# Completion signalling for the feed-forward down projection, the mixer output projection and the gate projections: increments attached to the matmuls and the waits renumbered

A Trainium2 kernel in raw Bass, reviewed for correctness before it was run.

## The reference

~~~python
import math
import jax, jax.numpy as jnp
from jax import lax
import numpy as np
import jax
import jax.numpy as jnp
D_MODEL = 1024
BATCH = 1
SEQ = 256
DEPTH = 1
N_META = 16
BLOCK = 128
D_FF = 2816
EPS = 1e-6
NEG_INF = -1e30
MLA_HEADS = 8
MLA_Q_RANK = 256
MLA_KV_RANK = 128
MLA_NOPE_DIM = 64
MLA_ROPE_DIM = 32
MLA_QK_DIM = MLA_NOPE_DIM + MLA_ROPE_DIM
MLA_V_DIM = 64
ROPE_THETA = 10000.0
FOX_HEADS = 8
FOX_HEAD_DIM = 64
D_MIX = MLA_HEADS * MLA_V_DIM + FOX_HEADS * FOX_HEAD_DIM
IN_SPLITS = (MLA_Q_RANK, MLA_KV_RANK, MLA_ROPE_DIM, 3 * FOX_HEADS * FOX_HEAD_DIM, FOX_HEADS)
D_IN = sum(IN_SPLITS)
def rms_norm(x, g):
    xf = x.astype(jnp.float32)
    y = xf * lax.rsqrt(jnp.mean(xf * xf, axis=-1, keepdims=True) + EPS)
    return (y * g.astype(jnp.float32)).astype(x.dtype)
def swiglu(x, w_gate, w_up, w_down):
    return (jax.nn.silu(x @ w_gate) * (x @ w_up)) @ w_down
def rope(x, pos):
    half = x.shape[-1] // 2
    inv_freq = 1.0 / (ROPE_THETA ** (jnp.arange(half, dtype=jnp.float32) / half))
    ang = pos.astype(jnp.float32)[:, None] * inv_freq[None, :]
    cos = jnp.cos(ang)[None, :, None, :].astype(x.dtype)
    sin = jnp.sin(ang)[None, :, None, :].astype(x.dtype)
    x1, x2 = x[..., :half], x[..., half:]
    return jnp.concatenate([x1 * cos - x2 * sin, x2 * cos + x1 * sin], axis=-1)
def block_causal_attention(q, k, v, scale, key_valid, cum=None):
    L = q.shape[1]
    outs = []
    for i in range(L // BLOCK):
        q0, q1 = i * BLOCK, (i + 1) * BLOCK
        s = jnp.einsum('bqhd,bkhd->bhqk', q[:, q0:q1], k[:, :q1],
                       preferred_element_type=jnp.float32) * scale
        if cum is not None:
            cq = jnp.transpose(cum[:, q0:q1], (0, 2, 1))[:, :, :, None]
            ck = jnp.transpose(cum[:, :q1], (0, 2, 1))[:, :, None, :]
            s = s + (cq - ck)
        q_pos = q0 + jnp.arange(BLOCK)
        k_pos = jnp.arange(q1)
        mask = (k_pos[None, :] <= q_pos[:, None]) & key_valid[None, :q1]
        s = jnp.where(mask[None, None], s, NEG_INF)
        p = jax.nn.softmax(s, axis=-1).astype(v.dtype)
        outs.append(jnp.einsum('bhqk,bkhd->bqhd', p, v[:, :q1]))
    return jnp.concatenate(outs, axis=1)
def hybrid_mixer(u, pos, key_valid, w_in, g_cq, w_uq, g_ckv, w_ukv, g_q_mla, g_k_mla,
                 b_forget, g_q_fox, g_k_fox, w_out):
    B, L, _ = u.shape
    proj = u @ w_in
    offs = [int(o) for o in np.cumsum(IN_SPLITS)[:-1]]
    c_q, c_kv, k_pe, fox_qkv, f_logit = jnp.split(proj, offs, axis=-1)
    q = (rms_norm(c_q, g_cq) @ w_uq).reshape(B, L, MLA_HEADS, MLA_QK_DIM)
    q = rms_norm(q, g_q_mla)
    q = jnp.concatenate([q[..., :MLA_NOPE_DIM], rope(q[..., MLA_NOPE_DIM:], pos)], axis=-1)
    kv = (rms_norm(c_kv, g_ckv) @ w_ukv).reshape(B, L, MLA_HEADS, MLA_NOPE_DIM + MLA_V_DIM)
    k_nope, v = kv[..., :MLA_NOPE_DIM], kv[..., MLA_NOPE_DIM:]
    k_pe_b = jnp.broadcast_to(k_pe[:, :, None, :], (B, L, MLA_HEADS, MLA_ROPE_DIM))
    k = rms_norm(jnp.concatenate([k_nope, k_pe_b], axis=-1), g_k_mla)
    k = jnp.concatenate([k[..., :MLA_NOPE_DIM], rope(k[..., MLA_NOPE_DIM:], pos)], axis=-1)
    o_mla = block_causal_attention(q, k, v, 1.0 / math.sqrt(MLA_QK_DIM), key_valid)
    fq, fk, fv = jnp.split(fox_qkv.reshape(B, L, 3, FOX_HEADS, FOX_HEAD_DIM), 3, axis=2)
    fq = rms_norm(fq[:, :, 0], g_q_fox)
    fk = rms_norm(fk[:, :, 0], g_k_fox)
    fv = fv[:, :, 0]
    log_f = jax.nn.log_sigmoid(f_logit.astype(jnp.float32) + b_forget.astype(jnp.float32))
    cum = jnp.cumsum(log_f, axis=1)
    o_fox = block_causal_attention(fq, fk, fv, 1.0 / math.sqrt(FOX_HEAD_DIM), key_valid, cum)
    o = jnp.concatenate([o_mla.reshape(B, L, MLA_HEADS * MLA_V_DIM),
                         o_fox.reshape(B, L, FOX_HEADS * FOX_HEAD_DIM)], axis=-1)
    return o @ w_out
def first_inputs(seed: int = 0) -> dict:
    key = jax.random.key(seed)
    ks = jax.random.split(key, 24)
    f32 = jnp.float32
    def nrm(k, shape, fan_in):
        return jax.random.normal(k, shape, f32) * (fan_in ** -0.5)
    def gain(k, n):
        return 1.0 + 0.02 * jax.random.normal(k, (DEPTH, n), f32)
    return {
        "x": jax.random.normal(ks[0], (BATCH, SEQ, D_MODEL), f32),
        "meta_tokens": jax.random.normal(ks[1], (N_META, D_MODEL), f32),
        "g_ffn1": gain(ks[2], D_MODEL),
        "w1_gate": nrm(ks[3], (DEPTH, D_MODEL, D_FF), D_MODEL),
        "w1_up": nrm(ks[4], (DEPTH, D_MODEL, D_FF), D_MODEL),
        "w1_down": nrm(ks[5], (DEPTH, D_FF, D_MODEL), D_FF),
        "g_mix": gain(ks[6], D_MODEL),
        "w_in": nrm(ks[7], (DEPTH, D_MODEL, D_IN), D_MODEL),
        "g_cq": gain(ks[8], MLA_Q_RANK),
        "w_uq": nrm(ks[9], (DEPTH, MLA_Q_RANK, MLA_HEADS * MLA_QK_DIM), MLA_Q_RANK),
        "g_ckv": gain(ks[10], MLA_KV_RANK),
        "w_ukv": nrm(ks[11], (DEPTH, MLA_KV_RANK, MLA_HEADS * (MLA_NOPE_DIM + MLA_V_DIM)), MLA_KV_RANK),
        "g_q_mla": gain(ks[12], MLA_QK_DIM),
        "g_k_mla": gain(ks[13], MLA_QK_DIM),
        "b_forget": jax.random.uniform(ks[14], (DEPTH, FOX_HEADS), f32, 1.0, 4.0),
        "g_q_fox": gain(ks[15], FOX_HEAD_DIM),
        "g_k_fox": gain(ks[16], FOX_HEAD_DIM),
        "w_out": nrm(ks[17], (DEPTH, D_MIX, D_MODEL), D_MIX),
        "g_ffn2": gain(ks[18], D_MODEL),
        "w2_gate": nrm(ks[19], (DEPTH, D_MODEL, D_FF), D_MODEL),
        "w2_up": nrm(ks[20], (DEPTH, D_MODEL, D_FF), D_MODEL),
        "w2_down": nrm(ks[21], (DEPTH, D_FF, D_MODEL), D_FF),
    }
def first_block(x, meta_tokens, g_ffn1, w1_gate, w1_up, w1_down, g_mix, w_in, g_cq, w_uq,
              g_ckv, w_ukv, g_q_mla, g_k_mla, b_forget, g_q_fox, g_k_fox, w_out,
              g_ffn2, w2_gate, w2_up, w2_down):
    B = x.shape[0]
    pad = BLOCK - N_META
    meta = jnp.broadcast_to(meta_tokens.astype(x.dtype)[None], (B, N_META, D_MODEL))
    h = jnp.concatenate([jnp.zeros((B, pad, D_MODEL), x.dtype), meta, x], axis=1)
    L = h.shape[1]
    idx = jnp.arange(L)
    key_valid = idx >= pad
    pos = jnp.maximum(idx - pad, 0).astype(jnp.int32)
    for l in range(DEPTH):
        h = h + 0.5 * swiglu(rms_norm(h, g_ffn1[l]), w1_gate[l], w1_up[l], w1_down[l])
        h = h + hybrid_mixer(rms_norm(h, g_mix[l]), pos, key_valid, w_in[l], g_cq[l], w_uq[l],
                             g_ckv[l], w_ukv[l], g_q_mla[l], g_k_mla[l], b_forget[l],
                             g_q_fox[l], g_k_fox[l], w_out[l])
        h = h + 0.5 * swiglu(rms_norm(h, g_ffn2[l]), w2_gate[l], w2_up[l], w2_down[l])
    return h[:, BLOCK:]
HG_HEADS = 8
HG_DK = 128
HG_DV = D_MODEL // HG_HEADS
HG_KW = HG_HEADS * HG_DK
HG_VW = HG_HEADS * HG_DV
HG_CHUNK = 32
CONV_WIDTH = D_MODEL
CONV_K = 31
IN_SIZES = (HG_KW, HG_KW, HG_VW, HG_VW, CONV_WIDTH, CONV_WIDTH, D_MODEL, D_MODEL)
IN_SPLITS_2 = tuple(int(s) for s in np.cumsum(IN_SIZES)[:-1])
N_IN = sum(IN_SIZES)
PEER_HEADS = 8
PEER_NKEYS = 128
PEER_EXPERTS = PEER_NKEYS * PEER_NKEYS
PEER_DQ = 256
PEER_TOPK = 16
PEER_BLOCK = 128
def rms_norm_2(x, g):
    xf = x.astype(jnp.float32)
    y = xf * lax.rsqrt(jnp.mean(xf * xf, axis=-1, keepdims=True) + EPS)
    return (y * g.astype(jnp.float32)).astype(x.dtype)
def layer_norm(x, g, b):
    xf = x.astype(jnp.float32)
    mu = jnp.mean(xf, axis=-1, keepdims=True)
    xc = xf - mu
    y = xc * lax.rsqrt(jnp.mean(xc * xc, axis=-1, keepdims=True) + EPS)
    return (y * g.astype(jnp.float32) + b.astype(jnp.float32)).astype(x.dtype)
def hgrn2_chunkwise(q, k, v, logf):
    B, S, H, dk = q.shape
    dv = v.shape[-1]
    n = S // HG_CHUNK
    def to_chunks(t):
        return t.reshape(B, n, HG_CHUNK, H, t.shape[-1]).transpose(1, 0, 3, 2, 4)
    causal = jnp.tril(jnp.ones((HG_CHUNK, HG_CHUNK), dtype=bool))
    def step(state, inp):
        qt, kt, vt, lt = inp
        bcum = jnp.cumsum(lt, axis=2)
        rel = bcum[:, :, :, None, :] - bcum[:, :, None, :, :]
        decay = jnp.exp(jnp.where(causal[:, :, None], rel, -jnp.inf))
        scores = jnp.einsum('bhtk,bhsk,bhtsk->bhts', qt, kt, decay)
        o = jnp.einsum('bhts,bhsv->bhtv', scores, vt)
        o = o + jnp.einsum('bhtk,bhkv->bhtv', qt * jnp.exp(bcum), state)
        blast = bcum[:, :, -1:, :]
        state = (jnp.exp(blast[:, :, 0, :])[..., None] * state
                 + jnp.einsum('bhsk,bhsv->bhkv', kt * jnp.exp(blast - bcum), vt))
        return state, o
    s0 = jnp.zeros((B, H, dk, dv), jnp.float32)
    _, o = lax.scan(step, s0, (to_chunks(q), to_chunks(k), to_chunks(v), to_chunks(logf)))
    return o.transpose(1, 0, 3, 2, 4).reshape(B, S, H, dv)
def causal_depthwise_conv(u, w, b):
    y = lax.conv_general_dilated(
        u, w[:, None, :].astype(u.dtype), window_strides=(1,),
        padding=((CONV_K - 1, 0),), dimension_numbers=('NWC', 'WIO', 'NWC'),
        feature_group_count=u.shape[-1])
    return y + b
def peer_layer(h, w_q, sub_keys, u_tab, v_tab):
    B, S, D = h.shape
    T = B * S
    hf = h.reshape(T, D)
    q = (hf @ w_q).reshape(T, PEER_HEADS, 2, PEER_DQ // 2)
    s = jnp.einsum('thpd,hpnd->thpn', q, sub_keys)
    sc, idx = lax.top_k(s, PEER_TOPK)
    cand = (sc[:, :, 0, :, None] + sc[:, :, 1, None, :]).reshape(T, PEER_HEADS, PEER_TOPK * PEER_TOPK)
    cidx = (idx[:, :, 0, :, None] * PEER_NKEYS + idx[:, :, 1, None, :]).reshape(T, PEER_HEADS, PEER_TOPK * PEER_TOPK)
    top_sc, pos = lax.top_k(cand, PEER_TOPK)
    eidx = jnp.take_along_axis(cidx, pos, axis=-1)
    gate = jax.nn.softmax(top_sc.astype(jnp.float32), axis=-1).astype(h.dtype)
    nb = T // PEER_BLOCK
    def block(args):
        hb, eb, gb = args
        act = jax.nn.gelu(jnp.einsum('thkd,td->thk', u_tab[eb], hb), approximate=False)
        return jnp.einsum('thk,thkd->td', gb * act, v_tab[eb])
    y = lax.map(block, (hf.reshape(nb, PEER_BLOCK, D),
                        eidx.reshape(nb, PEER_BLOCK, PEER_HEADS, PEER_TOPK),
                        gate.reshape(nb, PEER_BLOCK, PEER_HEADS, PEER_TOPK)))
    return y.reshape(B, S, D)
def second_inputs(seed: int = 0) -> dict:
    key = jax.random.key(seed)
    ks = jax.random.split(key, 24)
    L = DEPTH
    def nrm(k, shape, scale):
        return jax.random.normal(k, shape, jnp.float32) * scale
    return {
        'x': nrm(ks[0], (BATCH, SEQ, D_MODEL), 1.0),
        'c': nrm(ks[1], (BATCH, D_MODEL), 1.0),
        'ada_w': nrm(ks[2], (L, D_MODEL, 6 * D_MODEL), 0.5 * D_MODEL ** -0.5),
        'ada_b': nrm(ks[3], (L, 6 * D_MODEL), 0.02),
        'norm1_g': 1.0 + nrm(ks[4], (L, D_MODEL), 0.02),
        'w_in': nrm(ks[5], (L, D_MODEL, N_IN), D_MODEL ** -0.5),
        'lb_logits': nrm(ks[6], (L + 1, HG_KW), 0.5),
        'hg_norm_g': 1.0 + nrm(ks[7], (L, HG_VW), 0.02),
        'w_a': nrm(ks[8], (L, HG_VW, D_MODEL), HG_VW ** -0.5),
        'conv_w': nrm(ks[9], (L, CONV_K, CONV_WIDTH), CONV_K ** -0.5),
        'conv_b': nrm(ks[10], (L, CONV_WIDTH), 0.02),
        'conv_ln_g': 1.0 + nrm(ks[11], (L, CONV_WIDTH), 0.02),
        'conv_ln_b': nrm(ks[12], (L, CONV_WIDTH), 0.02),
        'w_b': nrm(ks[13], (L, CONV_WIDTH, D_MODEL), CONV_WIDTH ** -0.5),
        'w_out': nrm(ks[14], (L, D_MODEL, D_MODEL), D_MODEL ** -0.5),
        'norm2_g': 1.0 + nrm(ks[15], (L, D_MODEL), 0.02),
        'peer_wq': nrm(ks[16], (L, D_MODEL, PEER_HEADS * PEER_DQ), D_MODEL ** -0.5),
        'peer_keys': nrm(ks[17], (L, PEER_HEADS, 2, PEER_NKEYS, PEER_DQ // 2), (PEER_DQ // 2) ** -0.5),
        'peer_u': nrm(ks[18], (L, PEER_EXPERTS, D_MODEL), D_MODEL ** -0.5),
        'peer_v': nrm(ks[19], (L, PEER_EXPERTS, D_MODEL), PEER_HEADS ** -0.5),
        'final_g': 1.0 + nrm(ks[20], (D_MODEL,), 0.02),
    }
def second_block(x, c, ada_w, ada_b, norm1_g, w_in, lb_logits, hg_norm_g, w_a, conv_w, conv_b,
              conv_ln_g, conv_ln_b, w_b, w_out, norm2_g, peer_wq, peer_keys, peer_u, peer_v,
              final_g):
    B, S, D = x.shape
    lower_bounds = jnp.cumsum(jax.nn.softmax(lb_logits.astype(jnp.float32), axis=0), axis=0)
    def heads(t):
        return t.reshape(B, S, HG_HEADS, -1)
    h = x
    for l in range(DEPTH):
        ada = (jax.nn.silu(c) @ ada_w[l] + ada_b[l])[:, None, :]
        sh1, sc1, g1, sh2, sc2, g2 = jnp.split(ada, 6, axis=-1)
        u = rms_norm_2(h, norm1_g[l]) * (1 + sc1) + sh1
        z = u @ w_in[l]
        zq, zf, zi, zg, zca, zcb, zga, zgb = jnp.split(z, IN_SPLITS_2, axis=-1)
        lb = lower_bounds[l]
        f = lb + (1.0 - lb) * jax.nn.sigmoid(zf.astype(jnp.float32))
        o = hgrn2_chunkwise(heads(zq.astype(jnp.float32)), heads(1.0 - f),
                            heads(zi.astype(jnp.float32)), heads(jnp.log(f)))
        o = rms_norm_2(o, hg_norm_g[l].reshape(HG_HEADS, HG_DV)).reshape(B, S, HG_VW).astype(x.dtype)
        y_a = (o * jax.nn.silu(zg)) @ w_a[l]
        glu = zca * jax.nn.sigmoid(zcb)
        cv = causal_depthwise_conv(glu, conv_w[l], conv_b[l])
        cv = jax.nn.silu(layer_norm(cv, conv_ln_g[l], conv_ln_b[l]))
        y_b = cv @ w_b[l]
        merged = jax.nn.sigmoid(zga) * y_a + jax.nn.sigmoid(zgb) * y_b
        h = h + g1 * (merged @ w_out[l])
        u2 = rms_norm_2(h, norm2_g[l]) * (1 + sc2) + sh2
        h = h + g2 * peer_layer(u2, peer_wq[l], peer_keys[l], peer_u[l], peer_v[l])
    return rms_norm_2(h, final_g)
def setup_inputs(seed=0):
    out = dict(first_inputs(seed))
    for name, value in second_inputs(seed + 1).items():
        if name != "x":
            out[name + "_2"] = value
    return out
def reference(
    x, meta_tokens, g_ffn1, w1_gate, w1_up, w1_down, g_mix, w_in, g_cq, w_uq, g_ckv, w_ukv,
    g_q_mla, g_k_mla, b_forget, g_q_fox, g_k_fox, w_out, g_ffn2, w2_gate, w2_up, w2_down, c_2,
    ada_w_2, ada_b_2, norm1_g_2, w_in_2, lb_logits_2, hg_norm_g_2, w_a_2, conv_w_2, conv_b_2,
    conv_ln_g_2, conv_ln_b_2, w_b_2, w_out_2, norm2_g_2, peer_wq_2, peer_keys_2, peer_u_2,
    peer_v_2, final_g_2,
):
    x = first_block(
        x, meta_tokens, g_ffn1, w1_gate, w1_up, w1_down, g_mix, w_in, g_cq, w_uq, g_ckv, w_ukv,
        g_q_mla, g_k_mla, b_forget, g_q_fox, g_k_fox, w_out, g_ffn2, w2_gate, w2_up, w2_down,
    )
    return second_block(
        x, c_2, ada_w_2, ada_b_2, norm1_g_2, w_in_2, lb_logits_2, hg_norm_g_2, w_a_2, conv_w_2,
        conv_b_2, conv_ln_g_2, conv_ln_b_2, w_b_2, w_out_2, norm2_g_2, peer_wq_2, peer_keys_2,
        peer_u_2, peer_v_2, final_g_2,
    )
_drawn_inputs = setup_inputs
def setup_inputs(seed=0):
    import zlib
    import numpy as np
    out = dict(_drawn_inputs(seed))
    spreads = {}
    factors = {'g_ffn1': 5.328,
     'g_mix': 5.182,
     'g_cq': 8.0,
     'g_ckv': 8.0,
     'g_q_mla': 8.0,
     'g_k_mla': 8.0,
     'g_q_fox': 8.0,
     'g_k_fox': 8.0,
     'g_ffn2': 6.301,
     'ada_b_2': 3.912,
     'norm1_g_2': 8.0,
     'hg_norm_g_2': 45.881,
     'conv_b_2': 64.0,
     'conv_ln_g_2': 64.0,
     'conv_ln_b_2': 64.0,
     'norm2_g_2': 59.456,
     'final_g_2': 7.932}
    for name, (base, spread) in spreads.items():
        noise = np.random.default_rng([zlib.crc32(name.encode()), seed]).standard_normal(out[name].shape)
        drawn = base * np.exp(spread * noise) if base else spread * noise
        out[name] = jnp.asarray(drawn.astype(out[name].dtype))
    for name, factor in factors.items():
        out[name] = (out[name] * factor).astype(out[name].dtype)
    return out
~~~

## The kernel before

This version passed the check below.

Parts that the change does not touch are left out, as marked.

~~~python
from contextlib import ExitStack
import numpy as np
import concourse.bass as bass
from concourse import mybir
F32 = mybir.dt.float32
F32R = mybir.dt.float32r
U32 = mybir.dt.uint32
ACT = mybir.ActivationFunctionType
ALU = mybir.AluOpType
AX_X = mybir.AxisListType.X
P = 128
D = 1024
KT = D // P
SEQ = 256
N_META = 16
T = N_META + SEQ
X0 = N_META
TT = SEQ // P
D_FF = 2816
FT = D_FF // P
EPS = 1e-6
HEADS = 8
QK = 96
NOPE = 64
ROPE = 32
HD = 64
PE_ROW = 64
FL_ROW = 96
CONV_K = 31
PAD = CONV_K - 1
TOPK = 16
NKEYS = 128
RING = 4
BLOCKS = 16
PIECE = BLOCKS * P
HALF = PIECE // 2
ADA_Q = 4
ADA_W = 6 * D // ADA_Q
WIDE = 64
KEPT = 224
BOUNDARY = 256
ARENA_SLOTS = 11
SLOTS = ARENA_SLOTS + 2
HEAD_ROWS = TT * TOPK
ROWS = HEADS * HEAD_ROWS
GROUP = 4
SINGLE = ROWS - 3 * GROUP
GROUPS = [slice(n, n + GROUP) for n in range(0, SINGLE, GROUP)] + [slice(n, n + 1) for n in range(SINGLE, ROWS)]
RING_HEADS = [4, 5]
HALF_HEADS = {1: (4, 0), 3: (4, 1), 5: (5, 0), 7: (5, 1), 9: (6, 0), 11: (6, 1), 13: (7, 0), 15: (7, 1)}
FIRST_HEADS = 4
HEAD_SLOTS = [3, 4, 0, 8]
SLOT_ORDER = [1, 2, 5, 6, 7, 9, 10] + HEAD_SLOTS
GAIN_AFTER = 16
FINAL_STEPS = 5
HALF_D = D // 2
RESIDUAL_FROM = 44
DIAGS = 8
N_BLOCKS = NKEYS * NKEYS // P
W_IN_BLOCKS = 7
ADA_BLOCKS = 0
BEFORE_ADA = 32
FOX_SCALE = HD ** -0.5
MLA_SCALE = QK ** -0.5
NEG = -1e30
FFN_P = FT + FT * KT // BLOCKS
PARTS = [("ffn1", FFN_P), ("w_in", 8), ("w_out", 4), ("ffn2", FFN_P), ("z", 16), ("zi", 4), ("z_gate", 12),
         ("w_b", 4), ("w_a", 4), ("w_out_2", 4), ("wq", 8)]
BASE = {}
# ... lines 70 to 73 left out
N_PIECES = _at
VECS = [("g_ffn1", 8), ("g_mix", 8), ("g_ffn2", 8), ("norm1", 8), ("lb0", 8), ("lb1", 8), ("hg_g", 8),
        ("conv_b", 8), ("ln_g", 8), ("ln_b", 8), ("norm2", 8), ("c", 8), ("ada_b", 48), ("g_cq", 2),
        ("g_ckv", 1), ("g_q", 1), ("g_k", 1), ("g_fq", 1), ("g_fk", 1), ("b_f", 1), ("conv_w", 8 * CONV_K)]
COL = {}
# ... lines 79 to 82 left out
N_COLS = _at
CONSTS = [("ident", P), ("mean_d", P), ("mean_256", P), ("mean_128", P), ("mean_64", P), ("mean_96", P),
          ("ones", P), ("rot", P), ("cos", T), ("sin", T), ("neg_mask", P), ("iota", TOPK)]
CON = {}
# ... lines 87 to 90 left out
N_CONSTS = _at
LEVELS = [1, 2, 4, 8, 16, 32, 64, P]
def constants():
# ... lines 94 to 125 left out
    return c, masks.reshape(P, -1)
def runs(base, n, peel=0):
    at, out = base, []
    while at < base + n:
        left = base + n - at
        if at % RING == 0 and left >= 2 * RING and at - base >= peel:
            out.append((at, left // RING))
            at += left // RING * RING
# ... lines 134 to 136 left out
    return out
def each_piece(eng, base, n, body, peel=0):
    for at, turns in runs(base, n, peel):
        if not turns:
            body(at, at % RING, at // RING)
# ... lines 142 to 145 left out
def program(nc, a, out):
    ctx = ExitStack()
    with ctx:
        def sb(name, shape, dt=F32):
            return ctx.enter_context(nc.sbuf_tensor(name, shape, dt))
        def sem(name):
            return ctx.enter_context(nc.semaphore(name))
        pairs = nc.dram_tensor("pairs", (NKEYS * NKEYS, 2 * D), F32, kind="Internal").ap()
        ps = ctx.enter_context(nc.psum_tensor("ps", [P, 8, 512], F32))
# ... lines 155 to 172 left out
        ARENA = 34816
# ... lines 174 to 216 left out
        praw = view(12, T)
        assert spot[0] <= split, "the second feed-forward's first weights are split while the heads' outputs are used"
        lat_sq = act_g
        place(parts_end)
# ... lines 221 to 268 left out
        AT = view(HEADS, 3, P)
# ... lines 270 to 322 left out
        landed = [sem(f"weights_landed{i}") for i in range(RING)]
        used = sem("weights_used")
        x_in = sem("x_in")
        raw_done = sem("raw_done")
# ... lines 327 to 347 left out
        lo_done = sem("lo_done")
        half_used = sem("half_used")
        u_hi_done = sem("u_hi_done")
        u_lo_done = sem("u_lo_done")
# ... lines 352 to 355 left out
        glu_done = sem("glu_done")
        down_done = sem("down_done")
        h_done = sem("h_done")
        proj_ev = sem("proj_ev")
# ... lines 360 to 401 left out
        o_ev = sem("o_ev")
        wo_mm = sem("wo_mm")
        zi_ev = sem("zi_ev")
        z_mm = sem("z_mm")
        z_ev = sem("z_ev")
        sig_done = sem("sig_done")
# ... lines 408 to 465 left out
        PROJ_BANKS = 6
        STAT_BANKS = [0, 0, 0, 0, 3]
        HEAD_BANKS = [3, 4, 5, 7]
        FK_BANKS = [2, 0, 1, 2]
        NORM_BANKS = [0, 1, 2, 6]
        GATES = [ACT.Silu, ACT.Sigmoid, ACT.Sigmoid]
        Z_BANKS = [4, 5, 6, 7]
        GATE_BANKS = [4, 5, 6]
        LN_BANK = 7
        LEVEL_BANKS = [2, 0]
        GAPS = [0]
        GAPS.append(BASE["ffn2"] - BASE["w_out"])
        GAPS.append(GAPS[1] + BASE["w_b"] - BASE["z_gate"])
        def half_number(part, piece, e):
            return (piece - GAPS[part]) * 2 + e
        def w_parts(part):
# ... lines 482 to 484 left out
        NORM_COLS = [slice(0, T), slice(0, T), xc, xc, xc]
        CUM_ROWS = [slice(HD, HD + 2), slice(0, 2)]
        FOX_ROWS = [slice(0, HD + 2), slice(0, 2 * HD)]
        Y_BANKS = [0, 2]
        RING_SLOTS = [(BASE["wq"] + hd - FIRST_HEADS) % RING for hd in RING_HEADS]
        SLOT_AT = SLOT_ORDER * 3 + [ARENA_SLOTS] + SLOT_ORDER + [ARENA_SLOTS + 1]
        while len(SLOT_AT) < ROWS:
            SLOT_AT.append(SLOT_AT[-SLOTS])
        TURN = [SLOT_AT[:n].count(SLOT_AT[n]) for n in range(ROWS)]
# ... lines 494 to 507 left out
        def _(sp):
            sp.dma_start(h[:, :, :], a["x_t"]).then_inc(x_in, 16)
            def load(piece, slot):
                sp.wait_ge(used, piece - (RING - 1))
                src = a["stream"][piece] if isinstance(piece, int) else \
                    a["stream"][bass.ds(piece, 1)].rearrange("o p m -> p (o m)")
# ... lines 514 to 553 left out
            at += (KT // 2 - 2) * ADA_Q * ADA_BLOCKS
            for part, end, each in (("ffn2", "z_gate", 1), ("z_gate", "w_b", 2), ("w_b", "w_out_2", 1)):
                load_pieces(BASE[part], BASE[end], at, each)
                at += (BASE[end] - BASE[part]) * each
            def first_head(hd):
                sp.dma_start(rows[:, HEAD_SLOTS[hd], :], a["stream"][BASE["wq"] + hd]).then_inc(first_heads_in, 16)
            sp.wait_ge(half_used, half_number(2, BASE["w_a"], 0))
            for hd in range(FIRST_HEADS - 1):
                first_head(hd)
# ... lines 563 to 567 left out
            for hd in range(FIRST_HEADS, HEADS):
                turn = BASE["wq"] + hd - FIRST_HEADS
                sp.wait_ge(used, turn - (RING - 1))
                sp.dma_start(ring[:, turn % RING, :], a["stream"][BASE["wq"] + hd]).then_inc(landed[turn % RING], 16)
            sp.wait_ge(idx_done, score_pieces(HEADS - 1))
# ... lines 573 to 580 left out
        def _(pool):
# ... lines 582 to 584 left out
            def low(k, piece, slot, e):
                half = slot % 2 * 2 + e
                pool.wait_ge(hi_done, half_number(k, piece, e + 1))
                if e:
                    pool.wait_ge(lo_done, piece + (1 - GAPS[k]))
                    if isinstance(piece, int) and piece in (BASE["ffn2"], BASE["w_b"]):
                        pool.wait_ge(used, piece)
                _, lo, hi = w_parts(k)
                pool.tensor_tensor(lo[:, half, :], ring[:, slot, e * HALF:(e + 1) * HALF], hi[:, half, :], ALU.subtract
                                   ).then_inc(used if e else lo_done, 1)
            each_piece(pool, 0, FFN_P + 2, lambda piece, slot, turn: low(0, piece, slot, 1))
            for piece in range(BASE["w_in"] + 2, BASE["w_out"]):
                for e in range(2):
                    low(0, piece, piece % RING, e)
            pool.wait_ge(half_used, half_number(0, BASE["w_out"], 0))
            pool.memset(fqz[:, :, :], 0.0).then_inc(fox_set, 1)
            pool.memset(fk[0:HD, 1::2, :], 0.0).then_inc(fox_set, 1)
# ... lines 602 to 607 left out
            for hd in range(HEADS):
# ... lines 609 to 611 left out
                pool.dma_start(fk[row + 1:row + 2, hd, :], ncumz[of, :]).then_inc(cum_in, 16)
            each_piece(pool, BASE["ffn2"], FFN_P + 2, lambda piece, slot, turn: low(1, piece, slot, 1), peel=1)
            pool.wait_ge(h_done, 3 * KT)
            pool.memset(suf[:, :, :], 1.0).then_inc(suf_set, 1)
# ... lines 616 to 637 left out
        def _(act):
            act.dma_start(con[:, :], a["con"]).then_inc(con_in, 16)
            act.dma_start(cols[:, :], a["cols"]).then_inc(cols_in, 16)
            def high(k, piece, slot, turn, e):
                n = half_number(k, piece, e)
                if e == 0:
                    act.wait_ge(landed[slot], turn * 16 + 16)
                if not isinstance(n, int) or n >= 4:
                    act.wait_ge(half_used, n - 3)
                half = slot % 2 * 2 + e
                act.activation(w_parts(k)[0][:, half, :], ring[:, slot, e * HALF:(e + 1) * HALF], ACT.Copy).then_inc(hi_done, 1)
# ... lines 649 to 672 left out
            def ffn(k):
                base = BASE["ffn2" if k else "ffn1"]
                w = SEQ if k else T
                def body(piece, slot, turn):
                    act.wait_ge(half_used, half_number(k, piece, 1))
                    act.activation(act_g[:, slot, 0:w], ps[:, 2 * slot, 0:w], ACT.Silu).then_inc(silu_done, 1)
                    high2(k, piece, slot, turn)
                each_piece(act, base, FT, body, peel=0 if k else RING)
                each_piece(act, base + FT, FFN_P - FT - 1, lambda *piece: high2(k, *piece))
            def probs_out(n):
                t = n % TT
# ... lines 684 to 711 left out
            for i in range(12):
                piece = BASE["w_in"] + i // 2
                act.wait_ge(half_used, half_number(0, piece, i % 2 + 1))
                src = ps[:, i % PROJ_BANKS, 0:T]
                copy = act.activation(praw[:, i, :], src, ACT.Copy)
# ... lines 717 to 721 left out
                if i == 8:
                    act.wait_ge(lat_mm, 1)
                    act.activation(lat_rms[:, 0, :], ps[:, 6, 0:T], ACT.Sqrt, bias=eps[:, :]).then_inc(lat_sqrt, 1)
                    act.activation(lat_rms[:, 1, :], ps[:, 7, 0:T], ACT.Sqrt, bias=eps[:, :]).then_inc(lat_sqrt, 1)
            act.wait_ge(half_used, half_number(0, BASE["w_out"], 0))
            for t in range(3):
                n = P if t < 2 else N_META
# ... lines 729 to 778 left out
            norm(2)
            u_high(2)
            ffn(1)
            norm(3, [lambda: high2(1, BASE["z"] - 1, (BASE["z"] - 1) % RING, (BASE["z"] - 1) // RING)])
            act.wait_ge(lb_step, 3)
            for r in (1, 2):
                act.activation(lb[:, r], lb[:, r], ACT.Exp).then_inc(lb_e, 1)
            act.dma_start(keys, a["keys"]).then_inc(keys_in, 16)
            u_high(3)
            def z_copy(to, fn, piece, slot, turn):
                for e in range(2):
                    act.wait_ge(half_used, half_number(1, piece, e + 1))
                    tile = z_tiles[:, bass.ds(to + e, 1), :].rearrange("p o t -> p (o t)")
                    act.activation(tile, ps[:, Z_BANKS[slot % 2 * 2 + e], 0:SEQ], fn).then_inc(z_ev, 1)
                    high(1, piece + 2, (slot + 2) % RING, turn + (slot + 2) // RING, e)
            def unit(piece, slot, turn):
                if slot % 2 == BASE["z"] % 2:
                    z_copy(piece - BASE["z"], ACT.Copy, piece, slot, turn)
                else:
                    z_copy(piece - BASE["z"] + (KT - 1), ACT.Sigmoid, piece, slot, turn)
            def forget_or_query(piece, slot, turn):
                z_copy((piece - BASE["z"]) * 2, ACT.Copy, piece, slot, turn)
            def gate_copy(i):
                act.wait_ge(z_mm, i + 1)
                act.activation(gates[:, i // KT, i % KT, :], ps[:, GATE_BANKS[i % 3], 0:SEQ], GATES[i // KT]).then_inc(z_ev, 1)
            each_piece(act, BASE["z"], 8, unit)
            each_piece(act, BASE["z"] + 8, 8, forget_or_query)
            for piece in range(BASE["zi"] + 2, BASE["z_gate"]):
                for e in range(2):
                    high(1, piece, piece % RING, piece // RING, e)
            act.wait_ge(z_ev, 4 * KT)
            act.activation(z[:, 2], z[:, 2], ACT.Sigmoid).then_inc(sig_done, 1)
            act.wait_ge(lb_done, 1)
            act.wait_ge(sig_done, 1)
            for m in range(KT):
                act.activation(pre[:, m, :], pre[:, m, :], ACT.Identity, scale=lb[:, 1, m:m + 1], bias=lb[:, 0, m:m + 1]
                               ).then_inc(f_done, 1)
            act.wait_ge(f_done, KT)
            act.wait_ge(pad_done, KT // 2)
            act.activation(key, pre, ACT.Identity, scale=-1.0, bias=1.0).then_inc(f_done, 1)
            act.wait_ge(half_used, half_number(1, BASE["z_gate"] - 1, 2))
            for t in range(TT):
                for half in range(2):
                    act.activation(zi[:, t, half * 512:(half + 1) * 512], ps[:, t * 2 + half, :], ACT.Copy
                                   ).then_inc(zi_ev, 1)
            for i in range(18):
                gate_copy(i)
# ... lines 826 to 964 left out
        def _(dve):
# ... lines 966 to 1003 left out
            def low(k, piece, slot):
                half = slot % 2 * 2
                dve.wait_ge(hi_done, half_number(k, piece, 1))
                dve.tensor_tensor(w_lo[:, half, :], ring[:, slot, 0:HALF], w_hi_f[:, half, :], ALU.subtract).then_inc(lo_done, 1)
            def low2(k, piece, slot):
# ... lines 1009 to 1014 left out
            def ffn(k):
                base = BASE["ffn2" if k else "ffn1"]
                w = SEQ if k else T
                def body(piece, slot):
                    f = piece - (base - FT * k)
                    g = act_g[:, slot, 0:w]
                    dve.wait_ge(silu_done, f + 1)
                    dve.wait_ge(half_used, half_number(k, piece, 2))
                    dve.tensor_tensor(g, g, ps[:, 2 * slot + 1, 0:w], ALU.mult).then_inc(glu_made, 1)
                    dve.wait_ge(glu_made, f + 1)
                    dve.tensor_copy(glu_hi[:, bass.ds(piece - base, 1), 0:w].rearrange("p o t -> p (o t)"), g).then_inc(glu_high, 1)
                    dve.wait_ge(glu_high, f + 1)
                    dve.tensor_tensor(glu_lo[:, bass.ds(piece - base, 1), 0:w].rearrange("p o t -> p (o t)"), g,
                                      glu_hi_f[:, bass.ds(piece - base, 1), 0:w].rearrange("p o t -> p (o t)"), ALU.subtract
                                      ).then_inc(glu_done, 1)
                    low2(k, piece, slot)
                if k:
                    each_piece(dve, base, FT, lambda piece, slot, turn: body(piece, slot))
                    for piece in range(base + FT, base + FFN_P - 1):
                        low2(k, piece, piece % RING)
                else:
                    n = FT // (2 * RING)
                    with dve.Fori(0, n) as i:
                        for j in range(2 * RING):
                            body(i * (2 * RING) + j, j % RING)
                            if j % 2:
                                ada_add(i, j // 2)
                    for piece in range(n * 2 * RING, FFN_P):
                        if piece < FT:
                            body(piece, piece % RING)
                        elif piece < FFN_P - 1:
                            low2(k, piece, piece % RING)
                        if piece % 2 and piece < KT * ADA_Q:
                            ada_add(piece // (2 * RING), piece % (2 * RING) // 2)
                c = slice(0, T) if k == 0 else xc
                for m in range(KT):
                    dve.wait_ge(down_done, KT * k + m + 1)
                    dve.scalar_tensor_tensor(h[:, m, c], ps[:, m, 0:w], 0.5, h[:, m, c], ALU.mult, ALU.add
                                             ).then_inc(h_done, 1)
                low2(k, base + FFN_P - 1, (base + FFN_P - 1) % RING)
            low(0, 0, 0)
            norm(0, lambda k: V("g_ffn1", k))
            low(0, 1, 1)
            dve.wait_ge(silu_c_done, 1)
            ffn(0)
            norm(1, lambda k: V("g_mix", k))
            for n in range(2 * ADA_Q):
                ada_add(KT // 2 + n // ADA_Q, n % ADA_Q)
            dve.wait_ge(lat_sqrt, 2)
            dve.reciprocal(lat_rms[:, :, :], lat_rms[:, :, :]).then_inc(mrec_done, 1)
            dve.wait_ge(mrec_done, 1)
            for k in range(2):
                dve.scalar_tensor_tensor(cqn[:, k, :], praw[:, k, xc], V("g_cq", k), lat_rms[:, 0, xc], ALU.mult, ALU.mult
                                         ).then_inc(lat_done, 1)
            dve.scalar_tensor_tensor(ckvn, praw[:, 2, :], V("g_ckv"), lat_rms[:, 1, :], ALU.mult, ALU.mult
                                     ).then_inc(lat_done, 1)
            fr = slice(FL_ROW, FL_ROW + HEADS)
            then(dve.tensor_scalar(logf[fr, 1, :], praw[fr, 3, :], V("b_f")[fr], None, ALU.add), z_done)
            then(dve.tensor_scalar(logf[fr, 0, :], logf[fr, 1, :], 0.0, None, ALU.min), z_done)
            then(dve.scalar_tensor_tensor(logf[fr, 1, :], logf[fr, 0, :], -2.0, logf[fr, 1, :], ALU.mult, ALU.add), z_done)
# ... lines 1075 to 1077 left out
            dve.tensor_copy(ksq[pr, :, :], pe_sq[pr, None, :].broadcast_to([ROPE, HEADS, T])).then_inc(kpe_done, 1)
            dve.wait_ge(half_used, half_number(0, BASE["w_out"], 0))
            dve.tensor_scalar(km[pr, :, :], pe_all, V("g_k")[pr], None, ALU.mult).then_inc(kpe_done, 1)
            dve.wait_ge(fstat_sqrt, 2)
# ... lines 1082 to 1134 left out
                dve.wait_ge(s_mm, n + 1)
                dve.reduce_max(mx[:, n:n + 1], ps[:, n % 3, 0:keys_n], AX_X).then_inc(max_done, 1)
                dve.wait_ge(max_done, n + 1)
                dve.tensor_scalar(nmx[:, n:n + 1], mx[:, n:n + 1], q_scale(hd, t), -1.0, ALU.mult, ALU.mult
                                  ).then_inc(nmax_done, 1)
            def scale_p(n):
                t = n % TT
                keys_n = X0 + P * (t + 1)
                dve.wait_ge(exp_done, n + 1)
                dve.reciprocal(rinv[:, n:n + 1], rsum[:, n:n + 1]).then_inc(rinv_done, 1)
                dve.wait_ge(rinv_done, n + 1)
                dve.tensor_scalar(probs[:, n % 4, 0:keys_n], probs[:, n % 4, 0:keys_n], rinv[:, n:n + 1], None, ALU.mult
                                  ).then_inc(p_done, 1)
            units = 2 * HEADS * TT
            soft_max(0)
            for n in range(units):
                if n + 1 < units:
                    soft_max(n + 1)
                scale_p(n)
            for m in range(KT):
                for i in range(2 * m, 2 * m + 2):
                    if i < 2 * ADA_Q:
                        ada_add(KT - 2 + i // ADA_Q, i % ADA_Q)
                dve.wait_ge(wo_mm, m + 1)
                dve.tensor_tensor(h[:, m, xc], h[:, m, xc], ps[:, m, 0:SEQ], ALU.add).then_inc(h_done, 1)
            for piece in range(BASE["ffn2"], BASE["ffn2"] + 2):
                low(1, piece, piece % RING)
            norm(2, lambda k: V("g_ffn2", k))
            dve.wait_ge(ada_mm, 1)
            then(dve.tensor_tensor(ada[:, 0:24], ps[:, 1, 0:24], V("ada_b", 0, 24), ALU.add), ada_done)
            then(dve.scalar_tensor_tensor(gain1[:, :], ada[:, 8:16], 1.0, V("norm1", 0, KT), ALU.add, ALU.mult), ada_done)
            ffn(1)
            norm(3, lambda k: gain1[:, k:k + 1], lambda k: ada[:, k:k + 1])
            dve.wait_ge(ada_mm, 2)
            then(dve.tensor_tensor(ada[:, 24:48], ps[:, 1, 24:48], V("ada_b", 24, 24), ALU.add), ada_done)
            then(dve.scalar_tensor_tensor(gain2[:, :], ada[:, 32:40], 1.0, V("norm2", 0, KT), ALU.add, ALU.mult), ada_done)
            dve.wait_ge(lb_e, 2)
            then(dve.tensor_tensor(lb[:, 3], lb[:, 1], lb[:, 2], ALU.add), lb_step)
            then(dve.reciprocal(lb[:, 4], lb[:, 3]), lb_step)
            then(dve.tensor_tensor(lb[:, 0], lb[:, 1], lb[:, 4], ALU.mult), lb_step)
            dve.tensor_scalar(lb[:, 1], lb[:, 0], -1.0, 1.0, ALU.mult, ALU.add).then_inc(lb_done, 1)
            then(dve.memset(pad_glu[:, :, 0:PAD], 0.0), lb_step)
            cv = z[:, 0]
            TAPS = 2 * (CONV_K - 1)
            tap = [0]
            def unit_made(pair):
                both = slice(2 * pair, 2 * pair + 2)
# ... lines 1182 to 1197 left out
            def z_low(n):
                piece, e = BASE["z"] + 2 + n // 2, n % 2
                slot = piece % RING
                half = slot % 2 * 2 + e
                dve.wait_ge(hi_done, half_number(1, piece, e + 1))
                if n == 1:
                    dve.wait_ge(used, piece)
                dve.tensor_tensor(w_lo[:, half, :], ring[:, slot, e * HALF:(e + 1) * HALF], w_hi_f[:, half, :], ALU.subtract
                                  ).then_inc(used if e else lo_done, 1)
            for n in range(2 * (BASE["z_gate"] - BASE["z"] - 2)):
                z_low(n)
                if n % 4 == 3 and n // 4 < KT // 2:
# ... lines 1210 to 1250 left out
            dve.wait_ge(suf_set, 1)
            dve.wait_ge(half_used, half_number(1, BASE["z_gate"] - 1, 2))
            level_in(0)
            conv(24)
# ... lines 1255 to 1281 left out
            def late_low(n):
                piece = BASE["w_b"] + n
                slot = piece % RING
                half = slot % 2 * 2
                dve.wait_ge(hi_done, half_number(2, piece, 1))
                dve.tensor_tensor(late_lo[:, half, :], ring[:, slot, 0:HALF], late_hi_f[:, half, :], ALU.subtract
                                  ).then_inc(lo_done, 1)
# ... lines 1289 to 1300 left out
            def tile_made(name, m):
                dve.wait_ge(half_used, half_number(2, BASE[name], m + 1))
            for m in range(KT):
                if m == KT // 2:
# ... lines 1305 to 1510 left out
        def _(pe):
            def parts_ready(k, piece, e):
                if e:
                    pe.wait_ge(used, piece + 1)
                else:
                    pe.wait_ge(lo_done, piece + (1 - GAPS[k]))
            def split_tile(dst, k, piece, slot, e, w, ready=None, x=(u_hi, u_lo)):
# ... lines 1518 to 1520 left out
                for b in range(KT):
# ... lines 1522 to 1526 left out
                    mm = pe.matmul(dst, lo[:, half, block], x[0][:, b, 0:w], start=False, stop=(b == KT - 1))
                mm.then_inc(half_used, 1)
            def blk(slot, b):
                return ring[:, slot, b * P:(b + 1) * P]
            LAG = 3
# ... lines 1532 to 1541 left out
            def ffn(k):
                base = BASE["ffn2" if k else "ffn1"]
                w = SEQ if k else T
                def up(piece, slot, turn):
                    f = piece - (base - FT * k)
                    if not (k == 0 and isinstance(piece, int) and piece < RING):
                        pe.wait_ge(glu_done, f - (RING - 1))
                    first = isinstance(piece, int) and piece == base
                    if k and isinstance(piece, int) and piece == base + 2:
                        pe.wait_ge(ada_done, 1)
                    for e in range(2):
                        split_tile(ps[:, 2 * slot + e, 0:w], k, piece, slot, e, w,
                                   (lambda b: pe.wait_ge(u_lo_done, KT * 2 * k + b + 1)) if first and e == 0 else None)
                each_piece(pe, base, FT, up, peel=0 if k else RING)
                def sums_by_age():
                    for age in range(RING):
                        pe.wait_ge(glu_done, FT * (k + 1) - (RING - 1) + age)
                        slot = (base + FT - RING + age) % RING
                        yield from (2 * slot, 2 * slot + 1)
                def down(piece, slot, turn):
                    f = (piece - (base + FT)) * 2
                    for e in range(2):
                        half = slot % 2 * 2 + e
                        parts_ready(k, piece, e)
                        first = isinstance(f, int) and f + e == 0
                        hi = glu_hi[:, bass.ds(f + e, 1), 0:w].rearrange("p o t -> p (o t)")
                        lo = glu_lo[:, bass.ds(f + e, 1), 0:w].rearrange("p o t -> p (o t)")
                        for m in sums_by_age() if first else range(KT):
                            block = slice(m * P, (m + 1) * P)
                            pe.matmul(ps[:, m, 0:w], w_hi[:, half, block], hi, start=first, stop=False)
                            pe.matmul(ps[:, m, 0:w], w_hi[:, half, block], lo, start=False, stop=False)
                            mm = pe.matmul(ps[:, m, 0:w], w_lo[:, half, block], hi, start=False, stop=False)
                        mm.then_inc(half_used, 1)
                each_piece(pe, base + FT, FFN_P - FT - 1, down, peel=1)
                last = base + FFN_P - 1
                for e in range(2):
                    parts_ready(k, last, e)
                for m in range(KT):
                    block = slice(m * P, (m + 1) * P)
                    for e in range(2):
                        half = last % 2 * 2 + e
                        hi, lo = glu_hi[:, FT - 2 + e, 0:w], glu_lo[:, FT - 2 + e, 0:w]
                        pe.matmul(ps[:, m, 0:w], w_hi[:, half, block], hi, start=False, stop=False)
                        pe.matmul(ps[:, m, 0:w], w_hi[:, half, block], lo, start=False, stop=False)
                        mm = pe.matmul(ps[:, m, 0:w], w_lo[:, half, block], hi, start=False, stop=(e == 1))
                    mm.then_inc(down_done, 1)
                    if m >= LAG:
                        square_mean(2 * k + 1, m - LAG)
                pe.wait_ge(down_done, KT * (k + 1))
                pe.sem_inc(half_used, 1)
                pe.sem_inc(half_used, 1)
            def ada_sums(first, end):
                pe.wait_ge(ada_step, KT * ADA_Q + ADA_Q)
                flat = ada_acc.rearrange("p q w -> p (q w)")
                for m in range(first, end):
                    mm = pe.matmul(ps[:, 1, m:m + WIDE], flat[:, m * P:(m + 1) * P], C("ones")[:, 0:WIDE], start=True, stop=True)
                mm.then_inc(ada_mm, 1)
            def keep_warm(n):
                for i in range(n):
                    pe.matmul(ps[:, 7, 0:SEQ], C("mean_d"), con[:, 0:SEQ], start=True, stop=True)
            pe.wait_ge(con_in, 16)
            norm(0)
            keep_warm(9)
            ffn(0)
            norm(1, KT - LAG)
            keep_warm(12)
            def token_tiles(first, n):
                return [(first + s * P, min(P, T - first - s * P)) for s in range(n)]
            for p in range(6):
                piece = BASE["w_in"] + p
                for e in range(2):
                    i = 2 * p + e
                    if i >= PROJ_BANKS:
                        pe.wait_ge(proj_ev, i - PROJ_BANKS + 1)
# ... lines 1616 to 1623 left out
            for p in range(2):
                piece = BASE["w_in"] + 6 + p
                for e in range(2):
                    half = piece % 2 * 2 + e
                    parts_ready(0, piece, e)
                    for b in range(2):
                        k = p * 4 + e * 2 + b
                        wide = slice(b * 512, (b + 1) * 512)
                        for t, (at, n) in enumerate(token_tiles(0, 3)):
                            pe.matmul(ps[0:n, t, :], u_hi[:, k, at:at + n], w_hi[:, half, wide], start=(k == 0), stop=False)
                            pe.matmul(ps[0:n, t, :], u_lo[:, k, at:at + n], w_hi[:, half, wide], start=False, stop=False)
                            mm = pe.matmul(ps[0:n, t, :], u_hi[:, k, at:at + n], w_lo[:, half, wide], start=False, stop=(k == KT - 1))
                    mm.then_inc(half_used, 1)
            pe.wait_ge(proj_ev, 12)
            pe.wait_ge(lat_sqrt, 2)
# ... lines 1639 to 1767 left out
                    pe.matmul(ps[:, 5 + n % 2, 0:P], v[:, s, c], probsT[:, n % 2, s, :], start=(s == 0), stop=False)
                pe.matmul(ps[:, 5 + n % 2, 0:P], v[0:N_META, full, c], probsT[0:N_META, n % 2, full, :],
                          start=False, stop=True).then_inc(o_mm, 1)
            scores_of(0)
            scores_of(1)
            for n in range(units):
                if n + 2 < units:
                    scores_of(n + 2)
                if n == 0:
                    keep_warm(3)
                turn_probs(n)
                if n:
                    weigh(n - 1)
            weigh(units - 1)
            pe.wait_ge(o_ev, units)
            for p in range(4):
                piece = BASE["w_out"] + p
                slot = piece % RING
                pe.wait_ge(landed[slot], piece // RING * 16 + 16)
                for e in range(2):
                    m = 2 * p + e
                    for b in range(KT):
                        mm = pe.matmul(ps[:, m, 0:SEQ], blk(slot, e * KT + b), oT[:, b, 0:SEQ], start=(b == 0), stop=(b == KT - 1))
                    mm.then_inc(wo_mm, 1)
                pe.wait_ge(wo_mm, 2 * p + 2)
                pe.sem_inc(used, 1)
            norm(2)
            ada_sums(0, 24)
            ffn(1)
            norm(3, KT - LAG)
            ada_sums(24, 48)
            keep_warm(5)
            def z_piece(piece, slot, turn):
                m = (piece - BASE["z"]) * 2
                for e in range(2):
                    if not isinstance(m, int) or m + e >= 4:
                        pe.wait_ge(z_ev, m + e - 3)
                    first = isinstance(m, int) and m + e == 0
                    split_tile(ps[:, Z_BANKS[slot % 2 * 2 + e], 0:SEQ], 1, piece, slot, e, SEQ,
                               (lambda b: pe.wait_ge(u_lo_done, 3 * KT + b + 1)) if first else None)
            each_piece(pe, BASE["z"], 16, z_piece, peel=2)
            pe.wait_ge(ada_done, 4)
            for p in range(4):
                piece = BASE["zi"] + p
                slot = piece % RING
                for e in range(2):
                    half = slot % 2 * 2 + e
                    parts_ready(1, piece, e)
                    for b in range(2):
                        k = p % 2 * 4 + 2 * e + b
                        block = slice(b * 512, (b + 1) * 512)
                        for t in range(TT):
                            dst = ps[:, t * 2 + p // 2, :]
                            c = slice(t * P, (t + 1) * P)
                            pe.matmul(dst, u_hi[:, k, c], w_hi[:, half, block], start=(k == 0), stop=False)
                            pe.matmul(dst, u_hi[:, k, c], w_lo[:, half, block], start=False, stop=False)
                            mm = pe.matmul(dst, u_lo[:, k, c], w_hi[:, half, block], start=False, stop=(k == KT - 1))
                    mm.then_inc(half_used, 1)
            def gate_piece(p):
                piece = BASE["z_gate"] + p
                slot = piece % RING
                pe.wait_ge(landed[slot], piece // RING * 16 + 16)
                for e in range(2):
                    i = 2 * p + e
                    pe.wait_ge(z_ev, 4 * KT + max(i - 2, 0))
                    for b in range(KT):
                        mm = pe.matmul(ps[:, GATE_BANKS[i % 3], 0:SEQ], blk(slot, e * KT + b), u[:, b, 0:SEQ],
                                       start=(b == 0), stop=(b == KT - 1))
                    mm.then_inc(z_mm, 1)
                pe.wait_ge(z_mm, 2 * p + 2)
                pe.sem_inc(used, 1)
            def level(n):
                pe.wait_ge(lev_in, 2 * n + 1)
                if n >= 2:
                    pe.wait_ge(lev_out, n)
                kk = k_even[:, n % 2] if n else key
                bank = LEVEL_BANKS[n % 2]
                for hd in range(HEADS):
                    if LEVELS[n] < P:
                        for half in range(TT):
                            at = hd * TT + half
                            mm = pe.matmul(ps[:, bank + at // 8, at % 8 * HD:at % 8 * HD + HD], kk[:, hd, half * P:half * P + P],
                                           q_odd[:, n % 2, at * HD:at * HD + HD], start=True, stop=True)
                    else:
                        mm = pe.matmul(ps[:, bank + hd // 4, hd % 4 * P:hd % 4 * P + P], kk[:, hd, 0:P],
                                       q_odd[:, n % 2, hd * P:hd * P + P], start=True, stop=True)
                mm.then_inc(lev_mm, 1)
            gate_piece(0)
            pe.wait_ge(zi_ev, 4)
            pe.wait_ge(qk_done, 1)
            for hd in range(HEADS):
                for t in range(TT):
                    mm = pe.matmul(ps[:, 1, hd * TT + t:hd * TT + t + WIDE], qk[:, hd, t * P:(t + 1) * P], C("ones")[:, 0:WIDE],
                                   start=True, stop=True)
# ... lines 1862 to 2042 left out
def layout(x):
# ... lines 2044 to 2055 left out
    stream = np.concatenate(
        [ffn(1), _by_output(w_proj), _wide(w_in[:, 1440:1952]), _by_output(f["w_out"][0]), ffn(2)]
        + [np.stack([_by_output(zca), _by_output(zcb)], 1).reshape(-1, P, PIECE)]
        + [_by_output(w) for w in (zf, zq)] + [_wide(zi)] + [_by_output(w) for w in (zg, zga, zgb)]
# ... lines 2060 to 2091 left out
def kernel(**inputs):
# ... lines 2093 to 2096 left out
    args = {k[3:]: nc.dram_tensor(k, v.shape, mybir.dt.from_np(v.dtype), kind="ExternalInput").ap()
            for k, v in arrays.items()}
    out = nc.dram_tensor("out", (1, SEQ, D), F32, kind="ExternalOutput").ap()
# ... lines 2100 to 2103 left out
~~~

## The change

The tensor engine used to wait for its own last matmul and then issue separate `sem_inc` instructions to report a weight ring slot or a split-weight half as free. This version puts those increments on the final matmuls themselves, so the engine no longer stalls on its own completions. Each such matmul signals only one semaphore, so a consumer that needed the second tile of a piece, or the last output tile of a feed-forward, now waits on `used` or `half_used`. The remaining counts of `wo_mm`, `z_mm` and `down_done` are renumbered to match.

~~~diff
--- before.py
+++ after.py
@@ -798,9 +798,12 @@
                     z_copy(piece - BASE["z"] + (KT - 1), ACT.Sigmoid, piece, slot, turn)
             def forget_or_query(piece, slot, turn):
                 z_copy((piece - BASE["z"]) * 2, ACT.Copy, piece, slot, turn)
             def gate_copy(i):
-                act.wait_ge(z_mm, i + 1)
+                if i % 2:
+                    act.wait_ge(used, BASE["z_gate"] + i // 2 + 1)
+                else:
+                    act.wait_ge(z_mm, i // 2 + 1)
                 act.activation(gates[:, i // KT, i % KT, :], ps[:, GATE_BANKS[i % 3], 0:SEQ], GATES[i // KT]).then_inc(z_ev, 1)
             each_piece(act, BASE["z"], 8, unit)
             each_piece(act, BASE["z"] + 8, 8, forget_or_query)
             for piece in range(BASE["zi"] + 2, BASE["z_gate"]):
@@ -1047,9 +1050,12 @@
                         if piece % 2 and piece < KT * ADA_Q:
                             ada_add(piece // (2 * RING), piece % (2 * RING) // 2)
                 c = slice(0, T) if k == 0 else xc
                 for m in range(KT):
-                    dve.wait_ge(down_done, KT * k + m + 1)
+                    if m < KT - 1:
+                        dve.wait_ge(down_done, (KT - 1) * k + m + 1)
+                    else:
+                        dve.wait_ge(half_used, half_number(k, base + FFN_P - 1, 2))
                     dve.scalar_tensor_tensor(h[:, m, c], ps[:, m, 0:w], 0.5, h[:, m, c], ALU.mult, ALU.add
                                              ).then_inc(h_done, 1)
                 low2(k, base + FFN_P - 1, (base + FFN_P - 1) % RING)
             low(0, 0, 0)
@@ -1154,9 +1160,12 @@
             for m in range(KT):
                 for i in range(2 * m, 2 * m + 2):
                     if i < 2 * ADA_Q:
                         ada_add(KT - 2 + i // ADA_Q, i % ADA_Q)
-                dve.wait_ge(wo_mm, m + 1)
+                if m % 2:
+                    dve.wait_ge(used, BASE["w_out"] + m // 2 + 1)
+                else:
+                    dve.wait_ge(wo_mm, m // 2 + 1)
                 dve.tensor_tensor(h[:, m, xc], h[:, m, xc], ps[:, m, 0:SEQ], ALU.add).then_inc(h_done, 1)
             for piece in range(BASE["ffn2"], BASE["ffn2"] + 2):
                 low(1, piece, piece % RING)
             norm(2, lambda k: V("g_ffn2", k))
@@ -1583,14 +1592,14 @@
                         hi, lo = glu_hi[:, FT - 2 + e, 0:w], glu_lo[:, FT - 2 + e, 0:w]
                         pe.matmul(ps[:, m, 0:w], w_hi[:, half, block], hi, start=False, stop=False)
                         pe.matmul(ps[:, m, 0:w], w_hi[:, half, block], lo, start=False, stop=False)
                         mm = pe.matmul(ps[:, m, 0:w], w_lo[:, half, block], hi, start=False, stop=(e == 1))
-                    mm.then_inc(down_done, 1)
+                        if m == KT - 1:
+                            mm.then_inc(half_used, 1)
+                    if m < KT - 1:
+                        mm.then_inc(down_done, 1)
                     if m >= LAG:
                         square_mean(2 * k + 1, m - LAG)
-                pe.wait_ge(down_done, KT * (k + 1))
-                pe.sem_inc(half_used, 1)
-                pe.sem_inc(half_used, 1)
             def ada_sums(first, end):
                 pe.wait_ge(ada_step, KT * ADA_Q + ADA_Q)
                 flat = ada_acc.rearrange("p q w -> p (q w)")
                 for m in range(first, end):
@@ -1787,11 +1796,9 @@
                 for e in range(2):
                     m = 2 * p + e
                     for b in range(KT):
                         mm = pe.matmul(ps[:, m, 0:SEQ], blk(slot, e * KT + b), oT[:, b, 0:SEQ], start=(b == 0), stop=(b == KT - 1))
-                    mm.then_inc(wo_mm, 1)
-                pe.wait_ge(wo_mm, 2 * p + 2)
-                pe.sem_inc(used, 1)
+                    mm.then_inc(used if e else wo_mm, 1)
             norm(2)
             ada_sums(0, 24)
             ffn(1)
             norm(3, KT - LAG)
@@ -1832,11 +1839,9 @@
                     pe.wait_ge(z_ev, 4 * KT + max(i - 2, 0))
                     for b in range(KT):
                         mm = pe.matmul(ps[:, GATE_BANKS[i % 3], 0:SEQ], blk(slot, e * KT + b), u[:, b, 0:SEQ],
                                        start=(b == 0), stop=(b == KT - 1))
-                    mm.then_inc(z_mm, 1)
-                pe.wait_ge(z_mm, 2 * p + 2)
-                pe.sem_inc(used, 1)
+                    mm.then_inc(used if e else z_mm, 1)
             def level(n):
                 pe.wait_ge(lev_in, 2 * n + 1)
                 if n >= 2:
                     pe.wait_ge(lev_out, n)
~~~

## The check

The check is the build for the chip, then a run in the instruction-level simulator with its race detector on. The run must end, and the outputs must be finite and agree with the reference within bounds. The ways it can end:

A. it passes
B. a data race: two accesses to the same memory (SBUF, PSUM or DRAM) that nothing orders, a PSUM bank conflict among them
C. a semaphore race: a wait that different increments can meet, or an increment or clear that is not ordered with a wait and can change what the wait sees
D. deadlock or hang: instructions wait on each other for ever, whether the build finds the cycle, the simulator stops, or the run times out
E. NaN or inf turns up in an output or on the way
F. wrong values: finite, but they differ from the reference by more than the check allows
G. a read of memory that was never written or still holds another tile's data, or an access out of bounds
H. the build refuses the kernel: no space, an operand or instruction that the hardware rules do not allow, or a check of the builder such as low-precision accumulation
I. the chip stops the program with an error

## The review, before the run

**Layout numbers.** `FFN_P` is 22 + 11 = 33. The bases are `w_in` 33, `w_out` 41, `ffn2` 45, `z` 78, `zi` 94, `z_gate` 98, `w_b` 110. `GAPS[1]` is 4.

**`down_done` and `half_used`.** Each feed-forward now raises `down_done` seven times, for m = 0..6. DVE waits for `(KT - 1) * k + m + 1`, so 1..7 and then 8..14, which matches.
- For m = 7, DVE waits on `half_number(k, base + FFN_P - 1, 2)`. That is 66 for k = 0 and (77 − 4)·2 + 2 = 148 for k = 1.
- PE's totals there are 33·2 = 66 and (41 + 33)·2 = 148. The final increment sits on bank 7's last matmul, so the PSUM read is ordered.

**Early release of the split halves.** The first increment comes after m = 7, e = 0. By then every e = 0 matmul for m = 0..7 has been issued earlier on PE, and matmuls complete in order (the Trainium skill, TensorE page).
- `high(0, 34, e=0)` has n = 68 and waits for 65, which is exactly that increment. It overwrites half 0 while PE still reads half 1.
- For k = 1, piece 79 has n = 150 and waits for 147, which frees half 2 only.
- The low parts follow `hi_done`, so `w_lo` is covered transitively.

**Dropped `pe.wait_ge(down_done, ...)`.** PE then enters `norm`, whose squares presumably follow `h_done`, that is, DVE's bank reads. `keep_warm` on bank 7 and `ada_sums` on bank 1 come after that. The increments now occur before the last `square_mean`, so the dependency is weaker than before and no cycle is added.

**`w_out`.** `wo_mm` is raised four times, by even m. DVE waits for `m // 2 + 1`, so 1..4. Odd m waits for `used` at 42..45, each raised by the last matmul of e = 1. The ring slot is read by both e, and the increment is on the later one, so SP cannot reload it early.

**`used` has several producers.** This is the place for a semaphore race, so each handover was checked.
- Pool to PE: PE passed `pe.wait_ge(used, piece + 1)` for piece 40, so value 41 precedes increment 42.
- PE to Pool: Pool's first `ffn2` increment follows `pool.wait_ge(used, piece)` with 45.
- Pool to DVE: `if n == 1: dve.wait_ge(used, piece)` with 80.
- DVE to PE: `parts_ready(1, 97, 1)` waits for 98 before any gate matmul.
- PE to Pool: the `w_b` wait at 110.

Every value of `used` therefore has one possible producer, and the new DVE and Act waits are well defined.

**Gates.** `z_mm` is raised 12 times, and even i waits for `i // 2 + 1`. Odd i waits for `used` at 99..110.
- Bank reuse still goes through `pe.wait_ge(z_ev, 4 * KT + max(i - 2, 0))`: tile i reuses the bank of i − 3, and the wait needs copies 0..i − 3.
- Deadlock check: e = 1 of piece p needs copy 2p − 2, which needs e = 0 of piece p − 1. That was issued earlier, so there is no cycle.

**Removed self-waits.** PE writes to PSUM stay in program order, and a later matmul's increment covers earlier reads. `split_tile` already relies on this with one `mm.then_inc(half_used, 1)` for its whole run of matmuls.

**Numerics, shapes and dtypes.** No operand, `start`/`stop` flag or matmul order changes. No new memory is read.

**Least trust.** The renumbered semaphores could have a waiter in a section not shown. A leftover wait for `z_mm` 24, `wo_mm` 8 or `down_done` 16 would never be met. The shown consumers use `h_done`, `z_ev` and `half_used` for later reuse, and every visible wait on a renumbered semaphore was updated.

Chances: A 87%, B 3%, C 3%, D 5%, E 0.5%, F 0.5%, G 0.5%, H 0.5%, I 0%.

Forecast: A

## The result

The version passed the check. It also gave the right result on a Trainium2 chip.

## Which parts matter

Each of these was run through the same check:

- the change without its part at lines 1791 to 1793 (from `mm.then_inc(wo_mm, 1)`) of the kernel before: failed with a data race ("PsumBankConflict: PSUM bank conflict (core 0): DVE READ(ps) and the earlier PE WRITE(ps) both use PSUM bank 2, partitions 0-31, and nothing orders them: the earlier instruction is PE instruction #2401 and engine DVE is only synchronized with PE instructions through #2393. Two engines may not access one 2048-byte PSUM bank within the same 32-partition quadrant at the same time, reads included and whether or not their bytes overlap (here partitions 0-127 on PE and 0-127 on DVE): the bank is one single-ported RAM per partition and the hardware does not arbi")
- the change without its part at lines 1836 to 1838 (from `mm.then_inc(z_mm, 1)`) of the kernel before: failed with a data race ("PsumBankConflict: PSUM bank conflict (core 0): PE WRITE(ps) and the earlier Activation READ(ps) both use PSUM bank 6, partitions 0-31, and nothing orders them: the earlier instruction is Activation instruction #552 and engine PE is only synchronized with Activation instructions through #549. Two engines may not access one 2048-byte PSUM bank within the same 32-partition quadrant at the same time, reads included and whether or not their bytes overlap (here partitions 0-127 on Activation and 0-127 on PE): the bank is one single-ported RAM per partition and")

## Why

**Output projection (`w_out`).** The new line `mm.then_inc(used if e else wo_mm, 1)` raises `wo_mm` only for even m, four times in all. DVE waits `wo_mm` at `m // 2 + 1` for m = 0, 2, 4, 6, which is 1 to 4. For odd m it waits `used` at `BASE["w_out"] + m // 2 + 1`, which is 42 to 45. Each number is reached by the last matmul of the tile that DVE is about to read.

The run without the PE part confirms that producer and consumer belong together. There, both tiles of a piece still raise `wo_mm`. DVE's wait for m = 2 is 2, and tile 1 already meets that. Nothing then orders DVE's read of bank 2 with PE's writes of tile 2, and the run failed with `DVE READ(ps) and the earlier PE WRITE(ps) both use PSUM bank 2`. The slip makes the wait too early, so it shows as a bank conflict and not as a hang.

**Gate projections.** The same count holds: `z_mm` reaches 12 over the gate pieces, even copies wait `i // 2 + 1`, and odd copies wait `used` from 99. In the run without the PE part, copy 2 waits for `z_mm` 2, which tile 1 meets. Tile 2 lies in `GATE_BANKS[2]`, bank 6. The printed waits of PE on Act before tile 2, `pe.wait_ge(zi_ev, 4)` and `pe.wait_ge(z_ev, 4 * KT + max(i - 2, 0))`, which is 32 at i = 2, cover no gate copy. The message names bank 6, with Act's read earlier and PE's write later, unordered.

**Feed-forward down projection (no run leaves this part out).** `down_done` now rises seven times per feed-forward. DVE waits 1 to 7 and then 8 to 14 through `(KT - 1) * k + m + 1`. For m = 7 it waits `half_used` at 66 or 148, PE's totals at that point. Two slips would break it:
- Keeping `KT * k` would ask for 15 at k = 1, m = 6, with only 14 increments: a hang (not run).
- Keeping eight increments with the new waits would let k = 1, m = 0 pass on feed-forward 0's eighth increment, which is too early (not run).

**Early release of a split half.** The first `half_used` increment falls after m = 7, e = 0. By then every matmul on the e = 0 half has been issued before it, and matmuls complete in program order (the Trainium skill, TensorE page). Raising it at a smaller m would let Act overwrite a half still being read (not run).

**The removed self-waits.** `pe.wait_ge(down_done, KT * (k + 1))`, `pe.wait_ge(wo_mm, 2 * p + 2)` and `pe.wait_ge(z_mm, 2 * p + 2)` waited on PE's own increments, so they never made PE wait for DVE or Act. They were there so that the separate `sem_inc` meant completion. Attaching the increment to the last matmul gives that meaning directly.

**`used` with several producers.** At the new waits only PE can be next to raise it. PE passed `used` 41 for piece 40 before raising 42, and 98 for piece 97 before raising 99. Pool and DVE wait for 45, 80 and 110 before taking over. The passing run agrees.

**Not settled.** `norm` and `square_mean`, which reuse banks after these sections, are left out above. That they are ordered rests on the pass, not on a line that can be quoted.

## On a chip

Little is open here: the version also gave the right result on a Trainium2 chip. That result says nothing about speed, and the ordering relies on an increment attached to a matmul firing at its completion, which the Trainium skill's PSUM page states.

## The review in hindsight

The forecast was right. The deciding step was counting each renumbered semaphore against its waits: `wo_mm` to 4, `z_mm` to 12, `down_done` to 7 and 14, and `half_used` at 66 and 148. It then traced every handover of `used` to a single possible producer at each value.

The "Least trust" paragraph looked only for a wait left too high, which would hang. The two runs with a PE part left out failed the other way: extra increments met the halved waits too early, and two engines used a PSUM bank with nothing ordering them. Checking that each count is reached by the right tile, and not merely reached, covers both directions, and the review's per-tile numbers did that.

On the dropped wait, "the dependency is weaker than before" holds for the `half_used` increments, which used to follow the last `square_mean` and now precede it. It can be added that the removed wait was on PE's own semaphore, so it never made PE wait for DVE or Act.

## What to carry to other kernels

When a semaphore is raised less often and its waits are renumbered, check producer and consumers as one unit: for each wait, name the increment that first meets it and the tile that increment finishes. Half-renumbered counts need not hang. In both left-out runs here a wait passed one tile early and became a PSUM bank conflict. Where a shared semaphore gains a new waiter, also show that different increments cannot meet its wait.
